# A change to a kernel

A Trainium2 kernel in Tile for eight cores. Each change is traced through the code before it is run; then its result is given, and at the end why.

## The reference

~~~python
import math
import jax, jax.numpy as jnp
from jax import lax
import numpy as np
D_MODEL = 1024
BATCH = 1
SEQ = 512
DEPTH = 2
N_MIXERS = 2
N_A_LAYERS = (DEPTH + 1) // 2
N_B_LAYERS = DEPTH // 2
SSM_GROUP = 16
SSM_GROUPS = D_MODEL // SSM_GROUP
SSM_STATE = 64
N_DIR = 2
DT_MIN = 1e-3
DT_MAX = 1e-1
CONV_WIDTH = 3
MEM_LEN = 256
XATTN_HEADS = 4
XATTN_HEAD_DIM = D_MODEL // XATTN_HEADS
D_FF = 4 * D_MODEL
EPS = 1e-6
kernel_name = "hybrid_s5_shortconv_encoder"
def _rmsnorm(x, g):
    xf = x.astype(jnp.float32)
    y = xf * lax.rsqrt(jnp.mean(xf * xf, axis=-1, keepdims=True) + EPS)
    return (y * g.astype(jnp.float32)).astype(x.dtype)
def _ssm_combine(left, right):
    a_l, b_l = left
    a_r, b_r = right
    return a_r * a_l, a_r * b_l + b_r
def _s5_mixer(h, w_in, lam_re, lam_im, log_dt, b_re, b_im, c_re, c_im, d, w_glu, w_out):
    bsz, seq, _ = h.shape
    f32 = jnp.float32
    u = (h @ w_in).astype(f32).reshape(bsz, seq, SSM_GROUPS, SSM_GROUP)
    u_c = u.transpose(1, 0, 2, 3).astype(jnp.complex64)
    y = d.astype(f32)[None, None] * u
    for r in range(N_DIR):
        lam = lax.complex(lam_re[r].astype(f32), lam_im[r].astype(f32))
        dt = jnp.exp(log_dt[r].astype(f32))[:, None]
        a_bar = jnp.exp(lam * dt)
        b = lax.complex(b_re[r].astype(f32), b_im[r].astype(f32))
        b_bar = ((a_bar - 1.0) / lam)[..., None] * b
        bu = jnp.einsum('gph,lbgh->lbgp', b_bar, u_c)
        if r == 1:
            bu = jnp.flip(bu, axis=0)
        a_seq = jnp.broadcast_to(a_bar[None, None], (seq, 1) + a_bar.shape)
        _, states = lax.associative_scan(_ssm_combine, (a_seq, bu), axis=0)
        if r == 1:
            states = jnp.flip(states, axis=0)
        c = lax.complex(c_re[r].astype(f32), c_im[r].astype(f32))
        y = y + jnp.einsum('ghp,lbgp->blgh', c, states).real
    z = jax.nn.gelu(y.reshape(bsz, seq, D_MODEL))
    z = z * jax.nn.sigmoid(z @ w_glu.astype(f32))
    return (z @ w_out.astype(f32)).astype(h.dtype)
def _short_conv_mixer(h, w_in, conv_w, w_out):
    bcv = h @ w_in
    gate_b, gate_c, v = jnp.split(bcv, 3, axis=-1)
    z = gate_b * v
    pad = CONV_WIDTH // 2
    z = lax.conv_general_dilated(
        z, conv_w[:, None, :].astype(z.dtype), window_strides=(1,),
        padding=[(pad, pad)], dimension_numbers=('NWC', 'WIO', 'NWC'),
        feature_group_count=D_MODEL)
    return (gate_c * z) @ w_out
def _memory_xattn(h, m, w_q, w_kv, w_o):
    bsz, seq, _ = h.shape
    q = (h @ w_q).reshape(bsz, seq, XATTN_HEADS, XATTN_HEAD_DIM)
    k, v = jnp.split(m @ w_kv, 2, axis=-1)
    k = k.reshape(bsz, MEM_LEN, XATTN_HEADS, XATTN_HEAD_DIM)
    v = v.reshape(bsz, MEM_LEN, XATTN_HEADS, XATTN_HEAD_DIM)
    s = jnp.einsum('blnd,bmnd->bnlm', q, k).astype(jnp.float32) * (XATTN_HEAD_DIM ** -0.5)
    p = jax.nn.softmax(s, axis=-1).astype(v.dtype)
    o = jnp.einsum('bnlm,bmnd->blnd', p, v).reshape(bsz, seq, D_MODEL)
    return o @ w_o
def _sq_relu_mlp(h, w1, w2):
    a = jax.nn.relu(h @ w1)
    return (a * a) @ w2
def setup_float32(seed: int = 0) -> dict:
    key = jax.random.key(0)
    ks = iter(jax.random.split(key, 40))
    f32 = jnp.float32
    def nrm(shape, fan_in):
        return jax.random.normal(next(ks), shape, f32) * (fan_in ** -0.5)
    def gain(shape):
        return 1.0 + 0.02 * jax.random.normal(next(ks), shape, f32)
    x = jax.random.normal(next(ks), (BATCH, SEQ, D_MODEL), f32)
    mem = jax.random.normal(next(ks), (BATCH, MEM_LEN, D_MODEL), f32)
    norm_mix = gain((DEPTH, D_MODEL))
    norm_xattn = gain((DEPTH, D_MODEL))
    norm_mem = gain((DEPTH, D_MODEL))
    norm_ffn = gain((DEPTH, D_MODEL))
    norm_final = gain((D_MODEL,))
    na = N_A_LAYERS
    a_w_in = nrm((na, D_MODEL, D_MODEL), D_MODEL)
    ssm_shape = (na, N_DIR, SSM_GROUPS, SSM_STATE)
    a_lambda_re = -0.5 + 0.01 * jax.random.normal(next(ks), ssm_shape, f32)
    a_lambda_im = (math.pi * jnp.arange(SSM_STATE, dtype=f32)
                   + 0.01 * jax.random.normal(next(ks), ssm_shape, f32))
    a_log_dt = jax.random.uniform(next(ks), (na, N_DIR, SSM_GROUPS), f32,
                                  minval=math.log(DT_MIN), maxval=math.log(DT_MAX))
    a_b_re = nrm((na, N_DIR, SSM_GROUPS, SSM_STATE, SSM_GROUP), 2 * SSM_GROUP)
    a_b_im = nrm((na, N_DIR, SSM_GROUPS, SSM_STATE, SSM_GROUP), 2 * SSM_GROUP)
    a_c_re = nrm((na, N_DIR, SSM_GROUPS, SSM_GROUP, SSM_STATE), 2 * SSM_STATE)
    a_c_im = nrm((na, N_DIR, SSM_GROUPS, SSM_GROUP, SSM_STATE), 2 * SSM_STATE)
    a_d = jax.random.normal(next(ks), (na, SSM_GROUPS, SSM_GROUP), f32)
    a_w_glu = nrm((na, D_MODEL, D_MODEL), D_MODEL)
    a_w_out = nrm((na, D_MODEL, D_MODEL), D_MODEL)
    nb = N_B_LAYERS
    b_w_in = nrm((nb, D_MODEL, 3 * D_MODEL), D_MODEL)
    b_conv_w = nrm((nb, CONV_WIDTH, D_MODEL), CONV_WIDTH)
    b_w_out = nrm((nb, D_MODEL, D_MODEL), D_MODEL)
    x_w_q = nrm((DEPTH, D_MODEL, D_MODEL), D_MODEL)
    x_w_kv = nrm((DEPTH, D_MODEL, 2 * D_MODEL), D_MODEL)
    x_w_o = nrm((DEPTH, D_MODEL, D_MODEL), D_MODEL)
    f_w1 = nrm((DEPTH, D_MODEL, D_FF), D_MODEL)
    f_w2 = nrm((DEPTH, D_FF, D_MODEL), D_FF)
    return {"x": x, "mem": mem, "norm_mix": norm_mix, "norm_xattn": norm_xattn,
            "norm_mem": norm_mem, "norm_ffn": norm_ffn, "norm_final": norm_final,
            "a_w_in": a_w_in, "a_lambda_re": a_lambda_re, "a_lambda_im": a_lambda_im,
            "a_log_dt": a_log_dt, "a_b_re": a_b_re, "a_b_im": a_b_im,
            "a_c_re": a_c_re, "a_c_im": a_c_im, "a_d": a_d,
            "a_w_glu": a_w_glu, "a_w_out": a_w_out,
            "b_w_in": b_w_in, "b_conv_w": b_conv_w, "b_w_out": b_w_out,
            "x_w_q": x_w_q, "x_w_kv": x_w_kv, "x_w_o": x_w_o,
            "f_w1": f_w1, "f_w2": f_w2}
def reference_float32(x, mem, norm_mix, norm_xattn, norm_mem, norm_ffn, norm_final,
              a_w_in, a_lambda_re, a_lambda_im, a_log_dt, a_b_re, a_b_im,
              a_c_re, a_c_im, a_d, a_w_glu, a_w_out,
              b_w_in, b_conv_w, b_w_out,
              x_w_q, x_w_kv, x_w_o, f_w1, f_w2):
    h = x
    for i in range(DEPTH):
        hn = _rmsnorm(h, norm_mix[i])
        j = i // N_MIXERS
        if i % N_MIXERS == 0:
            mix = _s5_mixer(hn, a_w_in[j], a_lambda_re[j], a_lambda_im[j], a_log_dt[j],
                            a_b_re[j], a_b_im[j], a_c_re[j], a_c_im[j], a_d[j],
                            a_w_glu[j], a_w_out[j])
        else:
            mix = _short_conv_mixer(hn, b_w_in[j], b_conv_w[j], b_w_out[j])
        h = h + mix
        h = h + _memory_xattn(_rmsnorm(h, norm_xattn[i]), _rmsnorm(mem, norm_mem[i]),
                              x_w_q[i], x_w_kv[i], x_w_o[i])
        h = h + _sq_relu_mlp(_rmsnorm(h, norm_ffn[i]), f_w1[i], f_w2[i])
    return _rmsnorm(h, norm_final)
_drawn_inputs = setup_float32
def setup_float32(seed=0):
    import zlib
    import numpy as np
    out = dict(_drawn_inputs(seed))
    spreads = {}
    factors = {'norm_xattn': 8.0, 'norm_mem': 8.0, 'norm_final': 2.748, 'a_lambda_re': 8.0}
    for name, (base, spread) in spreads.items():
        noise = np.random.default_rng([zlib.crc32(name.encode()), seed]).standard_normal(out[name].shape)
        drawn = base * np.exp(spread * noise) if base else spread * noise
        out[name] = __import__('jax').numpy.asarray(drawn.astype(out[name].dtype))
    for name, factor in factors.items():
        out[name] = (out[name] * factor).astype(out[name].dtype)
    return out
def setup_inputs():
    return {k: jnp.asarray(v).astype(jnp.bfloat16) for k, v in setup_float32(0).items()}
def reference(**inputs):
    out = reference_float32(**{k: v.astype(jnp.float32) for k, v in inputs.items()})
    return jax.tree.map(lambda v: v.astype(jnp.bfloat16), out)
~~~

## The kernel

This version passes the check below. Parts that the changes do not touch are left out, as marked.

~~~python
import math
from concourse import mybir
from concourse import masks
F32, BF16, F16 = mybir.dt.float32, mybir.dt.bfloat16, mybir.dt.float16
AF = mybir.ActivationFunctionType
OP = mybir.AluOpType
AX = mybir.AxisListType
ALL = ("core_a", "core_b", "hbm")
GROUPS = [list(range(8))]
EPS = 1e-6
MAGIC = 12582912.0
TWO_PI = 6.283185
HALF = 256
def input_shard_spec():
    col = (None, None, ALL)
    ssm = (None, None, ALL, None)
    ssm5 = (None, None, ALL, None, None)
    return {
        "x": col, "a_w_in": col, "a_w_glu": col, "a_w_out": col, "b_w_out": col,
        "x_w_o": col, "f_w1": col, "f_w2": (None, ALL, None),
        "x_w_q": (None, None, ("core_a", "core_b")),
        "a_lambda_re": ssm, "a_lambda_im": ssm, "a_log_dt": col,
# ... lines 23 to 27 left out
def kernel(tc, ins, outs):
# ... lines 29 to 34 left out
    with ExitStack() as st:
        cst = st.enter_context(tc.sbuf_pool(name="cst", bufs=1))
        wp = st.enter_context(tc.sbuf_pool(name="wp", bufs=1))
        wk = st.enter_context(tc.sbuf_pool(name="wk", bufs=2))
        ex = st.enter_context(tc.sbuf_pool(name="ex", bufs=2))
        pp = st.enter_context(tc.psum_pool(name="pp", bufs=4))
        s5_scope = tc.sbuf_pool(name="s5", bufs=1)
        s5 = s5_scope.__enter__()
        def mm(shape=None, dt=F32):
            return pp.tile(shape or [128, 512], dt, name="mm", tag="mm", bufs=4)
        def mk(shape=None, dt=F32):
            return pp.tile(shape or [128, 512], dt, name="mk", tag="mk", bufs=1)
        def tr(shape, dt):
            return pp.tile(shape, dt, name="tr", tag="tr", bufs=2)
        def sm(shape, dt=F32):
            return pp.tile(shape, dt, name="sm", tag="sm", bufs=1)
        dma = nc.sync.dma_start
        V, S, G, T = nc.vector, nc.scalar, nc.gpsimd, nc.tensor
        gate = []
        def later(inst):
            for g in gate:
                tc.add_manual_dep(inst.ins, g.ins.name, mybir.DependencyInfo(
                    mybir.DependencyClass.Sync, mybir.DependencyReason.DATA), reason="load behind the exchange")
        def wload(name, src, n, parts=1, which=None, t=None):
            t = t or wp.tile([128, src.shape[0] // 128, n], BF16, name=name)
            v = src.rearrange("(k p) n -> p k n", p=128)
            kk = src.shape[0] // 128 // parts
            for i in which or range(parts):
                later(dma(out=t[:, i * kk:(i + 1) * kk], in_=v[:, i * kk:(i + 1) * kk]))
            return t
        PRE = S.preload_act_table_set
        PRE("natural_log_exp_and_others")
        xs = s5.tile([128, 4, 128], BF16, name="xs")
        gt = cst.tile([128, 128], BF16, name="gt")
        gt2 = cst.tile([128, 128], BF16, name="gt2")
        ldt = cst.tile([128, 2], BF16, name="ldt")
        V.memset(gt[:], 0.0)
        V.memset(gt2[:], 0.0)
        S.dma_start(out=xs[:], in_=ins["x"][0].rearrange("(b p) f -> p b f", p=128))
# ... lines 74 to 79 left out
        br = s5.tile([128, 8, 16], BF16, name="br")
        bi = s5.tile([128, 8, 16], BF16, name="bi")
        cr0 = s5.tile([128, 2, 64], BF16, name="cr0")
        ci0 = s5.tile([128, 2, 64], BF16, name="ci0")
# ... lines 84 to 88 left out
        db = s5.tile([128, 8, 16], BF16, name="db")
# ... lines 90 to 95 left out
        mem = cst.tile([128, 2, 1024], BF16, name="mem")
        w_k, w_v, w_q, w_o, w_1, w_2 = [], [], [], [], [], []
        def load_kv(i):
            load_k(i)
            load_v(i)
        def load_k(i):
            w_k.append(wload(f"w_k{i}", ins["x_w_kv"][i][:, bass.ds(head * 256, 256)], 256))
        def load_v(i):
            w_v.append(wload(f"w_v{i}", ins["x_w_kv"][i][:, bass.ds(head * 256 + 1024, 256)], 256))
        def load_layer(i):
            load_qo(i)
            load_1(i)
            load_2(i)
        def load_qo(i):
            w_q.append(wload(f"w_q{i}", ins["x_w_q"][i], 256))
            w_o.append(wload(f"w_o{i}", ins["x_w_o"][i], 128))
        def load_1(i):
            w_1.append(wload(f"w_1{i}", ins["f_w1"][i], 512, 2))
        def load_2(i):
            w_2.append(wload(f"w_2{i}", ins["f_w2"][i], 1024, 2))
        def warm(n):
            ps = mk()
            for _ in range(n):
                T.matmul(ps[:], idh[:], Zf[:, 0:512], start=True, stop=True)
        ET = mybir.EngineType
        order = tc.manual_schedule(engines={ET.PE, ET.Activation, ET.DVE})
        order.__enter__()
        idf = cst.tile([128, 128], F32, name="idf")
        masks.make_identity(nc, idf[:])
        idb = cst.tile([128, 128], BF16, name="idb")
        V.tensor_copy(idb[:], idf[:])
        idh = cst.tile([128, 128], F16, name="idh")
        V.tensor_copy(idh[:], idf[:])
        oneb = cst.tile([128, 1], BF16, name="oneb")
        V.memset(oneb[:], 1.0)
        epst = cst.tile([128, 1], F32, name="epst")
        V.memset(epst[:], EPS)
        halfpi = cst.tile([128, 1], F32, name="halfpi")
        V.memset(halfpi[:], math.pi / 2)
        ln16 = cst.tile([128, 1], F32, name="ln16")
        V.memset(ln16[:], -math.log(16.0))
        E = s5.tile([128, 18], F32, name="E")
        io = dict(channel_multiplier=0, allow_small_or_imprecise_dtypes=True)
        G.iota(E[0:64, 0:8], [[-1, 8]], base=7, **io)
        G.iota(E[64:128, 0:8], [[1, 8]], base=0, **io)
# ... lines 141 to 143 left out
        K64 = s5.tile([128, 64], F32, name="K64")
        G.iota(K64[:], [[1, 64]], base=0, **io)
        Z = s5.tile([128, 8, 240], F16, name="Z")
        SH = s5.tile([128, 352], F16, name="SH")
        G.memset(SH[:], 0.0)
        Zf = cst.tile([128, 512], F16, name="Zf")
# ... lines 150 to 152 left out
        def allgather(stream, src, dst, pattern):
            with tc.collective(replica_groups=GROUPS, shared_outs=[dst], sems=1, stream=stream) as cc:
                (recv,) = cc.sems
                inc = cc.remote_dma_broadcast_einops(dst, src, remote_sem=recv, repeat=pattern)
                sent.append(cc.last_trigger)
                cc.wait_inc(recv, inc, acquire=[dst])
        def alltoall(stream, src, dst, pattern):
            with tc.collective(replica_groups=GROUPS, shared_outs=[dst], sems=1, stream=stream) as cc:
                (recv,) = cc.sems
                inc = cc.remote_dma_broadcast_einops(dst, src, remote_sem=recv, rearrange=pattern)
                sent.append(cc.last_trigger)
                cc.wait_inc(recv, inc, acquire=[dst])
        def norm_part(half, h, g, tag=""):
            w = h.shape[-1]
            pay = ex.tile([128, w // 2 + w // 128], F32, name=f"pay{half}{tag}", tag=f"pay{half}{tag}", bufs=1 if tag else None)
            sq = wk.tile([128, HALF], BF16, name="sq", tag="sq")
            S.activation(sq[:, 0:w], h, AF.Square)
            V.tensor_scalar(pay[:, 0:w // 2].bitcast(F16), h, g, None, op0=OP.mult)
            return pay, sq, w, tag
        def norm_send(half, part):
            pay, sq, w, tag = part
            nb = w // 128
            ps = sm([128, nb])
            for b in range(nb):
                T.matmul(ps[:, b:b + 1], sq[:, b * 128:(b + 1) * 128], oneb[:], start=True, stop=True)
            (S.copy if tag else V.tensor_copy)(pay[:, w // 2:], ps[:])
            ev = (e2 if tag else ex).tile([128, 8, w // 2 + nb], F32, name=f"ev{half}{tag}", tag=f"ev{half}{tag}", bufs=1)
            allgather(f"s{2 if tag == 'b' else half}", pay[:], ev[:], "R p f -> S p R f")
            return ev
        def send_norm(half, h, g):
            return norm_send(half, norm_part(half, h, g))
        def stats(ssv, nb, *powers, bias=0.0):
            t = wk.tile([128, nb], F32, name="sst", tag="sst", bufs=4)
            V.tensor_reduce(t[:], ssv.rearrange("p r b -> p b r"), axis=AX.X, op=OP.add)
            S.activation(t[:], t[:], AF.Ln, scale=1.0 / 1024, bias=epst[:])
            rs = []
            for power in powers:
                r = wk.tile([128, nb], F32, name="rst", tag="rst", bufs=6)
                S.activation(r[:], t[:], AF.Exp, scale=power, bias=bias)
                rs.append(r)
            return rs if len(rs) > 1 else rs[0]
        def rows(r, nb, name, ps=None):
            ps = tr([128, nb, 128], F32) if ps is None else ps
            for b in range(nb):
                T.transpose(ps[:, b, :], r[:, b:b + 1].to_broadcast([128, 128]), idf[:])
            t = wk.tile([128, HALF], F32, name=name, tag=name)[:, 0:nb * 128]
            S.activation(t, ps[:].rearrange("p b t -> p (b t)"), AF.Copy)
            return t
        def gathered(ps, w, rhs, n=8, col=slice(0, 128)):
            for k in range(n):
                T.matmul(ps, w[:, k, col], rhs(k), start=(k == 0), stop=(k == n - 1))
        def gains(src, name, alloc=None):
            gps = (alloc or tr)([128, 128], BF16)
            T.transpose(gps[:], src[:], idb[:])
            t = cst.tile([128, 128], F32, name=name)
            (S.copy if alloc else V.tensor_copy)(t[:], gps[:])
            return t
        xps = tr([128, 4, 128], BF16)
# ... lines 211 to 214 left out
        h = [cst.tile([128, HALF], F32, name=f"h{c}") for c in range(2)]
        g_mix = [gc0[:, 32:33], gc0[:, 33:34]]
        evx = []
        dt = s5.tile([128, 8], F32, name="dt")
        xsq = wk.tile([128, 128], BF16, name="xsq", tag="xsq")
        for c in range(2):
            pay = ex.tile([128, HALF // 2 + 2], F32, name=f"pay{c}", tag=f"pay{c}")
# ... lines 222 to 224 left out
            ev = ex.tile([128, 8, HALF // 2 + 2], F32, name=f"ev{c}", tag=f"ev{c}", bufs=1)
            allgather(f"s{c}", pay[:], ev[:], "R p f -> S p R f")
            evx.append(ev)
            if c == 0:
                S.activation(dt[:], gc0[:, 64:72], AF.Exp)
        warm(8)
        gate[:] = sent[-2:]
        later(dma(out=mem[:], in_=ins["mem"][0].rearrange("(b p) f -> p b f", p=128)))
# ... lines 233 to 236 left out
        wk1 = wp.tile([128, 8, 256], BF16, name="w_k1")
        b_in = wp.tile([128, 3, 8, 128], BF16, name="b_in")
        b_out = None
        def b_in_load(s_):
            later(dma(out=b_in[:, s_], in_=ins["b_w_in"][0][:, bass.ds(pid * 128 + s_ * 1024, 128)].rearrange("(k p) n -> p k n", p=128)))
        lre, lim = gc0[:, 0:8], gc0[:, 8:16]
        sc = lambda n, w: s5.tile([128, 8, w], F32, name=n)
        s8 = lambda n: s5.tile([128, 8], F32, name=n)
# ... lines 245 to 249 left out
        alp = s5.tile([128, 8], F32, name="alp")
        tau = s5.tile([128, 8], F32, name="tau")
# ... lines 252 to 255 left out
        ang = s5.tile([128, 8, 18], F32, name="ang")
        rnd = s5.tile([128, 8, 18], F32, name="rnd")
# ... lines 258 to 262 left out
        Cre = s5.tile([128, 8, 16], F16, name="Cre")
        nCim = s5.tile([128, 8, 16], F16, name="nCim")
# ... lines 265 to 267 left out
        aang = s5.tile([128, 8, 18], F32, name="aang")
        S.activation(aang[:], ang[:], AF.Abs)
        S.activation(cosp[:], aang[:], AF.Sin, scale=-TWO_PI, bias=halfpi[:])
        rot = s5.tile([128, 8, 64], F32, name="rot")
        rrd = s5.tile([128, 8, 64], F32, name="rrd")
# ... lines 273 to 277 left out
        CZ = s5.tile([128, 2, 2, 8, 16], F16, name="CZ")
        G.memset(CZ[:], 0.0)
        are, aim = [s5.tile([128, 8, 16], F16, name=n) for n in ("are", "aim")]
        ar1, ai1 = s5.tile([128, 8], F32, name="ar1"), s5.tile([128, 8], F32, name="ai1")
# ... lines 282 to 288 left out
        areX, aimX = [s5.tile([128, 7, 8, 16], F16, name=n) for n in ("areX", "aimX")]
# ... lines 290 to 301 left out
        def cmul(eng, o_re, o_im, xr, xi, yr, yi, shape, tag, neg=False, mid=None):
            t = []
            for n in range(2):
                big = s5.tile([128, 2, (4 if eng is G else 7) if len(shape) == 4 else 8] + shape[2:], F16, name=f"{tag}{n}", tag=f"{tag}{n}", bufs=1)[:, :, 0:shape[1]]
                t += [big[:, 0], big[:, 1]]
            eng.tensor_tensor(t[0], xr, yr, op=OP.mult)
            eng.tensor_tensor(t[1], xi, yi, op=OP.mult)
            eng.tensor_tensor(o_re, t[0], t[1], op=OP.add if neg else OP.subtract)
            if mid:
                mid()
            eng.tensor_tensor(t[2], xr, yi, op=OP.mult)
            eng.tensor_tensor(t[3], xi, yr, op=OP.mult)
            return eng.tensor_tensor(o_im, t[2], t[3], op=OP.subtract if neg else OP.add)
        Bre = s5.tile([128, 8, 16], F16, name="Bre")
        Bim = s5.tile([128, 8, 16], F16, name="Bim")
        q3 = lambda t: t[:].unsqueeze(2).to_broadcast([128, 8, 16])
        PRE("natural_log_exp_and_others")
        sx = s5.tile([128, 4], F32, name="sx")
        rsx = s5.tile([128, 4], F32, name="rsx")
# ... lines 321 to 325 left out
        dec = s5.tile([128, 8, 64], F32, name="dec")
# ... lines 327 to 335 left out
        T.transpose(cps[:, 1, :], ci0[:].rearrange("q r p -> q (r p)"), idb[:])
        warm(6)
        S.activation(Cre[:], cps[:, 0, :].rearrange("q (g h) -> q g h", g=8), AF.Copy)
        S.activation(nCim[:], cps[:, 1, :].rearrange("q (g h) -> q g h", g=8), AF.Copy, scale=-1.0)
        rx = [rows(rsx[:, 2 * c:2 * c + 2], 2, "rb") for c in range(2)]
        usb = s5.tile([128, 8, 64], F16, name="usb")
        def put_u():
            for c in range(2):
                V.tensor_tensor(usb[:, :, c * 32:(c + 1) * 32].rearrange("p j k -> p k j"),
                                psu[c][:, 0:HALF].rearrange("p (k j) -> p k j", j=8),
                                rx[c][:].rearrange("p (k j) -> p k j", j=8), op=OP.mult)
# ... lines 347 to 349 left out
        WTre = s5.tile(sh4, F16, name="WTre")
        WTim = s5.tile(sh4, F16, name="WTim")
        Cr = s5.tile(sh4, F16, name="Cr")
        nCi = s5.tile(sh4, F16, name="nCi")
        def cpart(gs, eng=G, tag="pt", mid=None):
            cmul(eng, Cr[:, gs], nCi[:, gs], pw(are, 8, gs), pw(aim, 8, gs), vec(Cre, gs), vec(nCim, gs),
                 [128, gs.stop - gs.start, 8, 16], tag, neg=True, mid=mid)
        gs = slice(7, 8)
        last_g = cmul(G, WTre[:, gs], WTim[:, gs], pw(are, 0, gs), pw(aim, 0, gs), vec(Bre, gs), vec(Bim, gs), [128, 1, 8, 16], "pt")
        gs = slice(0, 7)
        cmul(V, WTre[:, gs], WTim[:, gs], areX[:], aimX[:], vec(Bre, gs), vec(Bim, gs), [128, 7, 8, 16], "rv", mid=put_u)
        dg = s5.tile([128, 8, 16], BF16, name="dg")
# ... lines 362 to 369 left out
        def win(t):
            ps = mm([128, 8, 128], F16)
            for g in range(8):
                T.transpose(ps[:, g, :], t[:, g].rearrange("p j h -> p (j h)"), idh[:])
            o = s5.tile([128, 8, 128], F16, name=f"Win{len(Win)}")
            Win.append(o)
            return o, ps
# ... lines 377 to 379 left out
        sinr = s5.tile([128, 8, 64], F16, name="sinr")
        cosr = s5.tile([128, 8, 64], F16, name="cosr")
# ... lines 382 to 389 left out
        U = s5.tile([128, 8, 64], F16, name="U")
        o, psW = win(WTim)
        def copies():
            V.tensor_copy(U[:], psU[:])
            V.tensor_copy(o[:], psW[:])
# ... lines 395 to 397 left out
        for n in range(2):
            ps = mm([128, 8, 64])
            for g in range(8):
                T.matmul(ps[0:64, g, 1:64], Win[n][:, g, 0:64], U[:, g, 0:63], start=True, stop=True)
                T.matmul(ps[64:128, g, 1:64], Win[n][:, g, 64:128], U[:, g, 63:0:-1], start=True, stop=True)
            o = s5.tile([128, 8, 64], F16, name=f"w16{n}")
            G.memset(o[:, :, 0:1], 0.0)
            S.copy(o[:, :, 1:64], ps[:, :, 1:64])
            w16.append(o)
        memT = cst.tile([128, 8, 256], BF16, name="memT")
# ... lines 408 to 413 left out
        psF = mm([128, 2, 8, 16])
        T.matmul(psF[:, 0], idb[:], dg[:], start=True, stop=False)
        for r in range(2):
            for g in range(8):
                for n, wt in enumerate((WTre, WTim)):
                    T.matmul(psF[:, r, g, :], wt[:, g].rearrange("p j h -> p (j h)"), CZ[:, r, n, g, :],
                             start=(r == 1 and n == 0), stop=(n == 1 and (r == 1 or g == 7)))
        warm(5)
        PRE("gelu_apprx_tanh_and_others")
        Fs = s5.tile([128, 2, 8, 16], F16, name="Fs")
        S.activation(Fs[:], psF[:], AF.Copy)
        s3 = [128, 8, 64]
        ta = lambda n, dt_=F16: s5.tile(s3, dt_, name=n, tag=n, bufs=1)
# ... lines 427 to 432 left out
        tt(wr[:], p1[:], p2[:], op=OP.add)
        tt(p3[:], w16[1][:], cosr[:], op=OP.mult)
        tt(wi[:], p3[:], p4[:], op=OP.subtract)
        hr, hi_ = ta("hr"), ta("hi")
        f2 = lambda t: t[:].rearrange("p g k -> p (g k)")
        V.tensor_tensor_scan(f2(hr), f2(dec), f2(wr), 0.0, op0=OP.mult, op1=OP.add)
        V.tensor_tensor_scan(f2(hi_), f2(dec), f2(wi), 0.0, op0=OP.mult, op1=OP.add)
        sr, si = ta("sr"), ta("si")
        q1, q2, q3_, q4 = ta("p1"), ta("p2"), ta("p3"), ta("p4")
        for gs in (slice(0, 4), slice(4, 8)):
            tt(q1[:, gs], hr[:, gs], cosr[:, gs], op=OP.mult)
            tt(q2[:, gs], hi_[:, gs], sinr[:, gs], op=OP.mult)
            tt(q3_[:, gs], hr[:, gs], sinr[:, gs], op=OP.mult)
            tt(q4[:, gs], hi_[:, gs], cosr[:, gs], op=OP.mult)
            for o_, a_, b_, op_ in ((sr, q1, q2, OP.subtract), (si, q3_, q4, OP.add)):
                tt(o_[0:64, gs], a_[0:64, gs], b_[0:64, gs], op=op_)
                tt(o_[64:128, gs, ::-1], a_[64:128, gs], b_[64:128, gs], op=op_)
        g_mem = [gc[:, 16:24], gc[:, 24:32]]
        g_xat = [gc[:, 34:35], gc[:, 35:36]]
        g_ffn = [gc[:, 36:37], gc[:, 37:38]]
        g_fin = gc[:, 38:39]
        mh = ml = None
        def gained(i, ks, low=False):
            for k in ks:
                S.activation(mh[:, k, :], memT[:, k, :], AF.Copy, scale=g_mem[i][:, k:k + 1])
                if low:
                    lows(i, (k,))
        def lows(i, ks):
            for k in ks:
                V.scalar_tensor_tensor(ml[:, k, :], memT[:, k, :], g_mem[i][:, k:k + 1], mh[:, k, :], op0=OP.mult, op1=OP.subtract)
        def new_gained():
            nonlocal mh
            mh = wk.tile([128, 8, 256], F16, name="mh", tag="mh", bufs=1)
        def new_low():
            nonlocal ml
            ml = wk.tile([128, 8, 256], F16, name="ml", tag="ml", bufs=1)
        kv = [tuple(cst.tile([128, 2, 256], F16, name=f"{n}{i}") for n in ("kh", "kl", "vv")) for i in range(2)]
        kps, vps = {}, {}
        def k_mm(i, d, low):
            if not low:
                kps[d] = (mk if d == 0 else tr)([128, 256], F32)
            for k in range(8):
                T.matmul(kps[d][:], w_k[i][:, k, d * 128:(d + 1) * 128], (ml if low else mh)[:, k, :],
                         start=(k == 0 and not low), stop=(k == 7 and low))
        def k_out(i, d):
            kh, kl, vv = kv[i]
            kf = wk.tile([128, 256], F32, name="kf", tag="kf")
            V.tensor_tensor(kf[:], kps[d][:], rmb[:], op=OP.mult)
            S.activation(kh[:, d, :], kf[:], AF.Copy)
            with tc.issue_after(sent[-1].ins):
                G.tensor_tensor(kl[:, d, :], kf[:], kh[:, d, :], op=OP.subtract)
        def v_mm(i, b, ks=range(8)):
            if ks[0] == 0:
                vps[b] = (mm if i == 0 else mk)([128, 256])
            for k in ks:
                T.matmul(vps[b][:], mh[:, k, b * 128:(b + 1) * 128], w_v[i][:, k, :], start=(k == 0), stop=(k == 7))
        def v_out(i, b):
            S.activation(kv[i][2][:, b, :], vps[b][:], AF.Copy, scale=rm[:, b:b + 1])
        M = s5.tile([128, 8, 128], F16, name="M")
        for j4 in range(2):
            ps = mm([128, 4, 8, 16])
            for jj in range(4):
                j = j4 * 4 + jj
                T.matmul(ps[:, jj], SH[:, 112 + (7 - j) * 16:240 + (7 - j) * 16], Fs[:, 0], start=True, stop=False)
                T.matmul(ps[:, jj], SH[:, 112 - j * 16:240 - j * 16], Fs[:, 1], start=False, stop=True)
            S.activation(M[:].rearrange("p g (j h) -> p j g h", j=8)[:, j4 * 4:(j4 + 1) * 4], ps[:], AF.Copy)
        new_gained()
        new_low()
        gained(0, range(2))
        warm(3)
        zT = s5.tile([64, 8, 8, 16], F16, name="zT")
        for g4 in range(2):
            ps = mm([64, 4, 128])
            for gg in range(4):
                g = g4 * 4 + gg
                T.matmul(ps[:, gg, :], U[:, g, :], M[:, g, :], start=True, stop=False)
                for s_, c_ in ((sr, Cr), (si, nCi)):
                    T.matmul(ps[:, gg, :], s_[:, g, :], c_[:, g].rearrange("p j h -> p (j h)"), start=False, stop=(s_ is si))
            S.activation(zT[:, :, g4 * 4:(g4 + 1) * 4, :].rearrange("k j g h -> k g j h"), ps[:].rearrange("k g (j h) -> k g j h", j=8), AF.Gelu_apprx_tanh)
        gained(0, range(2, 8))
        warm(2)
        zps = tr([128, 8, 64], F16)
        for j in range(8):
            T.transpose(zps[:, j, :], zT[:, j].rearrange("k g h -> k (g h)"), idh[0:64, 0:64])
        lows(0, range(2))
        z, evz = [], []
        for c in range(2):
            t = cst.tile([128, HALF], F16, name=f"z{c}")
            V.tensor_copy(t[:].rearrange("p (k j) -> p j k", j=8), zps[:, :, c * 32:(c + 1) * 32])
            z.append(t)
            e = ex.tile([128, 8, HALF], F16, name=f"eg{c}", tag=f"eg{c}")
            allgather(f"s{c}", t[:], e[:], "R p f -> S p R f")
            evz.append(e)
        k_mm(0, 0, False)
        k_mm(0, 1, False)
        lows(0, range(2, 8))
        mss = cst.tile([128, 2], F32, name="mss")
        rm = cst.tile([128, 2], F32, name="rm")
        for b in range(2):
            S.activation(WTre[:].bitcast(BF16).rearrange("p g j h -> p (g j h)"), mem[:, b, :], AF.Square, accum_out=mss[:, b:b + 1])
        dgf = cst.tile([128, 128], BF16, name="dgf")
        hf = [cst.tile([128, HALF], F16, name=f"hf{c}") for c in range(2)]
        dgw = cst.tile([128, 3, 128], BF16, name="dgw")
        gate[:] = sent[-2:-1]
        load_v(1)
        evg = []
        for c in range(2):
            ps = mm()
            gathered(ps[:, 0:HALF], w_glu, lambda k: evz[c][:, k, :])
            th = wk.tile([128, HALF], F16, name="th", tag="th")
            S.activation(th[:], ps[:, 0:HALF], AF.Tanh, scale=0.5)
            z2 = ex.tile([128, HALF], F16, name=f"z2{c}", tag=f"pl{c}")
            V.scalar_tensor_tensor(z2[:], th[:], 1.0, z[c][:], op0=OP.add, op1=OP.mult)
            e = ex.tile([128, 8, HALF], F16, name=f"eg{c}", tag=f"eg{c}")
            allgather(f"s{c}", z2[:], e[:], "R p f -> S p R f")
            evg.append(e)
        PRE("natural_log_exp_and_others")
        S.activation(rm[:], mss[:], AF.Ln, scale=1.0 / 1024, bias=epst[:])
        S.activation(rm[:], rm[:], AF.Exp, scale=-0.5)
        v_mm(0, 0)
        v_mm(0, 1)
        v_out(0, 0)
        v_out(0, 1)
        new_gained()
        for k in range(6):
            V.tensor_scalar(mh[:, k, :], memT[:, k, :], g_mem[1][:, k:k + 1], None, op0=OP.mult)
        gained(1, range(6, 8))
        s5_scope.__exit__(None, None, None)
        wp = st.enter_context(tc.sbuf_pool(name="wp1", bufs=1, reuse_waits="tile"))
        e2 = st.enter_context(tc.sbuf_pool(name="e2", bufs=1, reuse_waits="tile"))
        def xattn_send(i, c, fill=None):
            sq = wk.tile([128, HALF], BF16, name="sq", tag="sq")
            S.activation(sq[:], h[c][:], AF.Square)
            fill() if fill else warm(3)
            ps = sm([128, 2])
            for b in range(2):
                T.matmul(ps[:, b:b + 1], sq[:, b * 128:(b + 1) * 128], oneb[:], start=True, stop=True)
            pay = e2.tile([128, 2, 128], F16, name=f"qp{c}", tag=f"qp{c}")
            V.tensor_scalar(pay[:], h[c][:].rearrange("p (e t) -> p e t", e=2), g_xat[i], None, op0=OP.mult)
            rep = e2.tile([128, 4, 2, 65], F32, name=f"qr{c}", tag=f"qr{c}", bufs=1)
            V.tensor_copy(rep[:, :, :, 0:64], pay[:].bitcast(F32).unsqueeze(1).to_broadcast([128, 4, 2, 64]))
            V.tensor_copy(rep[:, :, :, 64:65], ps[:].unsqueeze(1).unsqueeze(3).to_broadcast([128, 4, 2, 1]))
            ev = e2.tile([128, 8, 65], F32, name=f"qe{c}", tag=f"qe{c}", bufs=1)
            alltoall(f"s{c}", rep[:].rearrange("p a e t -> p (a e) t"), ev[:], "R p S f -> S p R f")
            return ev
        gate[:] = sent[-2:-1]
        w_k.append(wload("w_k1", ins["x_w_kv"][1][:, bass.ds(head * 256, 256)], 256, t=wk1))
        rmb = None
        pso = [mm(), mm()]
        def proj(c):
            gathered(pso[c][:, 0:HALF], w_out, lambda k: evg[c][:, k, :])
        def proj_add(c, fill):
            V.scalar_tensor_tensor(h[c][:], pso[c][:, 0:HALF], 0.5, h[c][:], op0=OP.mult, op1=OP.add)
            return xattn_send(0, c, fill)
        def keys():
            nonlocal rmb
            rmb = rows(rm, 2, "rmb")
            k_mm(0, 0, True)
        proj(0)
        qe = [proj_add(0, lambda: proj(1))]
        qe.append(proj_add(1, keys))
        k_mm(0, 1, True)
        k_out(0, 0)
        k_out(0, 1)
        gate[:] = sent[-1:]
        b_in_load(0)
        b_in_load(1)
        def b_out_load():
            nonlocal b_out
            b_out = wload("b_out", ins["b_w_out"][0], 128)
        def attention(i, qe, kv):
            kh, kl, vv = kv
            p_, out_ = [], []
            def start(c):
                return stats(qe[c][:, :, 64:65], 1, -0.5, bias=ln16[:])
            def query(c):
                ps = mm([128, 2, 128])
                for d in range(2):
                    for k in range(8):
                        T.matmul(ps[:, d, :], w_q[i][:, k, d * 128:(d + 1) * 128], qe[c][:, k, 0:64].bitcast(F16), start=(k == 0), stop=(k == 7))
                return ps
            def split(ps):
                qh = wk.tile([128, 2, 128], F16, name="qh", tag="qh")
                ql = wk.tile([128, 2, 128], F16, name="ql", tag="ql")
                S.activation(qh[:], ps[:], AF.Copy)
                V.tensor_tensor(ql[:], ps[:], qh[:], op=OP.subtract)
                return qh, ql
            def scores(q):
                qh, ql = q
                ps = mm()
                n = 0
                for a_, b_ in ((qh, kh), (qh, kl), (ql, kh)):
                    for d in range(2):
                        T.matmul(ps[:, 0:256], a_[:, d, :], b_[:, d, :], start=(n == 0), stop=(n == 5))
                        n += 1
                return ps
            def weights(ps, r16):
                mx = wk.tile([128, 1], F32, name="mx", tag="mx")
                V.reduce_max(mx[:], ps[:, 0:256], axis=AX.X)
                nm = wk.tile([128, 1], F32, name="nm", tag="nm")
                V.scalar_tensor_tensor(nm[:], mx[:], -1.0, r16[:], op0=OP.mult, op1=OP.mult)
                pe = wk.tile([128, 256], F16, name="pe", tag="pe")
                sm_ = wk.tile([128, 1], F32, name="smx", tag="smx")
                S.activation(pe[:], ps[:, 0:256], AF.Exp, scale=r16[:], bias=nm[:], accum_out=sm_[:])
                V.reciprocal(sm_[:], sm_[:])
                pn = wk.tile([128, 256], F16, name="pn", tag="pn")
                V.tensor_scalar(pn[:], pe[:], sm_[:], None, op0=OP.mult)
                return pn
            def turned(pn):
                pt = tr([128, 2, 128], F16)
                for b in range(2):
                    T.transpose(pt[:, b, :], pn[:, b * 128:(b + 1) * 128], idh[:])
                pts = wk.tile([128, 2, 128], F16, name="pts", tag="pts")
                V.tensor_copy(pts[:], pt[:])
                return pts
            def send_o(c, pts):
                ps = mm([128, 2, 128])
                for d in range(2):
                    for b in range(2):
                        T.matmul(ps[:, d, :], vv[:, b, d * 128:(d + 1) * 128], pts[:, b, :], start=(b == 0), stop=(b == 1))
                o = ex.tile([128, 2, 128], F16, name=f"o{c}", tag=f"pl{c}")
                S.activation(o[:], ps[:], AF.Copy)
                e = ex.tile([128, 8, 2, 128], F16, name=f"eg{c}", tag=f"eg{c}")
                allgather(f"s{c}", o[:].rearrange("p d t -> p (d t)"), e[:].rearrange("p r d t -> p r (d t)"), "R p f -> S p R f")
                out_.append(e)
            r0 = start(0)
            warm(1)
            q0 = split(query(0))
            r1 = start(1)
            s0 = scores(q0)
            q1 = query(1)
            pn0 = weights(s0, r0)
            q1 = split(q1)
            v_mm(1, 0, range(4)) if i == 0 else warm(2)
            t0 = turned(pn0)
            s1 = scores(q1)
            send_o(0, t0)
            pn1 = weights(s1, r1)
            v_mm(1, 0, range(4, 8)) if i == 0 else warm(2)
            t1 = turned(pn1)
            if i == 0:
                v_out(1, 0)
            send_o(1, t1)
            return out_
        def xattn_out(i, c, e):
            ps = mm([128, 2, 128])
            for k in range(8):
                T.matmul(ps[:], w_o[i][:, k, :], e[:, (k // 2) * 2:(k // 2) * 2 + 2, k % 2, :], start=(k == 0), stop=(k == 7))
            V.tensor_tensor(h[c][:], ps[:].rearrange("p e t -> p (e t)"), h[c][:], op=OP.add)
        def up(i, c, ev, a, ms):
            for m in ms:
                ps = mm()
                gathered(ps[:, 0:HALF], w_1[i], lambda k: ev[:, k, 0:HALF // 2].bitcast(F16), col=slice(m * 128, (m + 1) * 128))
                rl = wk.tile([128, HALF], F16, name="rl", tag="rl")
                S.activation(rl[:], ps[:, 0:HALF], AF.Relu)
                V.tensor_tensor(a[:, m, :], rl[:], rl[:], op=OP.mult)
        def down(i, c, a, mid={}, lo=0, hi=HALF, tag=""):
            w = hi - lo
            n = 512 // w
            part = e2.tile([128, 8, w], BF16, name=f"pt{c}{tag}", tag=f"pt{c}{tag}", bufs=1)
            for f2_ in range(8 // n):
# ... lines 694 to 704 left out
                elif f2_ % 2:
                    V.tensor_copy(dst, ps[:])
                else:
                    S.activation(dst, ps[:], AF.Copy)
            rv = e2.tile([128, 8, w], BF16, name=f"rv{c}{tag}", tag=f"rv{c}{tag}", bufs=1)
            alltoall(f"s{c + (lo > 0)}", part[:], rv[:], "R p S f -> S p R f")
            return rv
        def mlp_sum(rv, w=HALF):
            ps = mm()
            for r in range(8):
                T.matmul(ps[:, 0:w], idb[:], rv[:, r, :], start=(r == 0), stop=(r == 7))
            return ps
        def mlp_add(c, ps, r2, lo=0, hi=HALF, dst=None):
            w = hi - lo
            t = wk.tile([128, HALF], F32, name="mt", tag="mt")
            V.tensor_tensor(t[:, 0:w], ps[:, 0:w], r2[:, lo:hi], op=OP.mult)
            V.tensor_tensor(h[c][:, lo:hi] if dst is None else dst, t[:, 0:w], h[c][:, lo:hi], op=OP.add)
        def mlp_out(c, rv, r2, lo=0, hi=HALF, dst=None):
            mlp_add(c, mlp_sum(rv, hi - lo), r2, lo, hi, dst)
        def attn_ffn(i, qe):
# ... lines 725 to 734 left out
            if i == 0:
                v_mm(1, 1)
            else:
                warm(3)
            ev.append(norm_send(0, part))
            if i == 0:
                v_out(1, 1)
            xattn_out(i, 1, oe[1])
            part = norm_part(1, h[1][:], g_ffn[i])
            if i == 0:
                k_mm(1, 0, False)
            else:
                warm(3)
            ev.append(norm_send(1, part))
            if i == 0:
# ... lines 750 to 753 left out
                lows(1, range(4, 8))
            else:
                warm(1)
            a = [e2.tile([128, 4, HALF], BF16, name="a", tag="a", bufs=2) for c in range(2)]
            st0 = stats(ev[0][:, :, HALF // 2:], 2, -1.0)
# ... lines 759 to 766 left out
            up(i, 1, ev[1], a[1], range(1, 4))
            mlp_out(0, rv0, r20, dst=hf[0][:] if i else None)
            return a[1], st1
        zc = cst.tile([128, 514], F16, name="zc")
        G.memset(zc[:, 0:1], 0.0)
        G.memset(zc[:, 513:514], 0.0)
        def conv_in(ps, ev, s_, ks=range(8)):
            w = ps.shape[-1]
            for k in ks:
                T.matmul(ps, b_in[:, s_, k, :], ev[:, k, 0:w // 2].bitcast(F16), start=(k == 0), stop=(k == 7))
        def conv_z(v, b, r, lo):
            w = v.shape[-1]
            vr = wk.tile([128, HALF], F32, name="vr", tag="vr")
            V.tensor_tensor(vr[:, 0:w], v, r, op=OP.mult)
            V.tensor_tensor(zc[:, 1 + lo:1 + lo + w], b, vr[:, 0:w], op=OP.mult)
        def conv(c):
            ps = mm()
            for t_ in range(3):
                o = c * HALF + t_
                T.matmul(ps[:, 0:HALF], dgw[:, t_, :], zc[:, o:o + HALF], start=(t_ == 0), stop=(t_ == 2))
            return ps
        def conv_send(c, ps):
            zp = ex.tile([128, HALF], F16, name=f"zp{c}", tag=f"pl{c}")
            V.tensor_tensor(zp[:], ps[:, 0:HALF], gcs[c][:], op=OP.mult)
            e = ex.tile([128, 8, HALF], F16, name=f"eg{c}", tag=f"eg{c}")
            allgather(f"s{c}", zp[:], e[:], "R p f -> S p R f")
            ecv.append(e)
        ecv = []
        gcs = [wk.tile([128, HALF], F32, name="gcc", tag="gcc") for _ in range(2)]
# ... lines 796 to 798 left out
        def send_first():
            evc[0] = norm_send(0, part)
# ... lines 801 to 806 left out
        pa = norm_part(1, h[1][:, 0:128], g_mix[1], "a")
        k_mm(1, 0, True)
        conv_in(psv[:, 0:HALF], evc[0], 2, range(4))
        ea = norm_send(1, pa)
# ... lines 811 to 818 left out
        conv_in(psb[:, 0:HALF], evc[0], 0, range(6, 8))
        ra_, rag = stats(ea[:, :, 64:], 1, -1.0, -0.5)
        k_out(1, 0)
        conv_z(psv[:, 0:HALF], psb[:, 0:HALF], ra, 0)
        psa = mm()
        conv_in(psa[:, 0:128], ea, 2)
        conv_in(psa[:, 128:256], ea, 0)
        ra = rows(ra_, 1, "rc")
        psg = mm()
        conv_in(psg[:, 0:HALF], evc[0], 1)
        conv_z(psa[:, 0:128], psa[:, 128:256], ra, HALF)
        rb_, rbg = stats(eb[:, :, 64:], 1, -1.0, -0.5)
        V.tensor_tensor(gcs[0][:], psg[:, 0:HALF], rb, op=OP.mult)
        conv_send(0, conv(0))
        psb = mm()
        conv_in(psb[:, 0:128], eb, 2)
        rb = rows(rb_, 1, "rc")
        conv_in(psb[:, 128:256], eb, 0)
        rag = rows(rag, 1, "rd")
        conv_z(psb[:, 0:128], psb[:, 128:256], rb, HALF + 128)
        psg = mm()
        conv_in(psg[:, 0:128], ea, 1)
        V.tensor_tensor(gcs[1][:, 0:128], psg[:, 0:128], rag, op=OP.mult)
        rbg = rows(rbg, 1, "rd")
        conv_in(psg[:, 128:256], eb, 1)
        V.tensor_tensor(gcs[1][:, 128:256], psg[:, 128:256], rbg, op=OP.mult)
        conv_send(1, conv(1))
        qe = []
        for c in range(2):
            ps = mm()
            gathered(ps[:, 0:HALF], b_out, lambda k: ecv[c][:, k, :])
            V.tensor_tensor(h[c][:], ps[:, 0:HALF], h[c][:], op=OP.add)
            qe.append(xattn_send(1, c, lambda: k_mm(1, 1, c == 1)))
        k_out(1, 1)
        gate[:] = sent[-1:]
        load_2(1)
        def fin_part(hf):
            sq = wk.tile([128, HALF], BF16, name="sq", tag="sq")[:, 0:hf.shape[-1]]
            S.activation(sq, hf, AF.Square)
            return hf, sq
        def fin_send(c, part, lo, hi):
            hf, sq = part
            nb = (hi - lo) // 128
            pt = tr([128, nb, 128], F32)
            for b in range(nb):
                T.matmul(pt[:, b, :], hf[:, b * 128:(b + 1) * 128], dgf[:], start=True, stop=True)
            ps = sm([128, nb])
            for b in range(nb):
                T.matmul(ps[:, b:b + 1], sq[:, b * 128:(b + 1) * 128], oneb[:], start=True, stop=True)
            pay = ex.tile([128, 65 * nb], F32, name=f"fp{c}{lo}", tag=f"fp{c}{lo}", bufs=1)
            V.tensor_copy(pay[:, 0:64 * nb].bitcast(F16), pt[:].rearrange("p b f -> p (b f)"))
            S.copy(pay[:, 64 * nb:], ps[:])
            ev = e2.tile([128, 8, 65 * nb], F32, name=f"fe{c}{lo}", tag=f"fe{c}{lo}", bufs=1)
            allgather(f"s{c + (lo > 0)}", pay[:], ev[:], "R p f -> S p R f")
            return ev
        def emit(c, ev, lo, b, r, eng):
            tag = "pt0" if c == 0 else "pt1a" if lo == 0 else "rv1b"
            w = HALF if c == 0 else 128
            if (c, lo) not in outs_:
                outs_[c, lo] = e2.tile([128, 8, w], BF16, name=tag, tag=tag, bufs=1)[:].rearrange("p r (b f) -> p (r b) f", f=128)
            ot = outs_[c, lo][:, b * 8:(b + 1) * 8, :]
            src = ev[:, :, b * 64:(b + 1) * 64].bitcast(F16)
            if eng is V:
                V.tensor_scalar(ot, src, r[:, b:b + 1], None, op0=OP.mult)
            else:
                S.activation(ot, src, AF.Copy, scale=r[:, b:b + 1])
            t0 = c * HALF + lo + b * 128
            dma(out=out[0, t0:t0 + 128, :], in_=ot.rearrange("p r f -> p (r f)"))
        outs_ = {}
        a1, st1 = attn_ffn(1, qe)
        part0 = fin_part(hf[0][:])
        evf = {}
        def send_first():
            evf[0] = fin_send(0, part0, 0, HALF)
        rva = down(1, 1, a1, {}, 0, 128, "a")
        rvb = down(1, 1, a1, {0: send_first}, 128, HALF, "b")
        r21 = rows(st1, 2, "rb")
        mlp_out(1, rva, r21, 0, 128, hf[1][:, 0:128])
        ea = fin_send(1, fin_part(hf[1][:, 0:128]), 0, 128)
        r0 = stats(evf[0][:, :, 128:], 2, -0.5)
        mlp_out(1, rvb, r21, 128, HALF, hf[1][:, 128:HALF])
        eb = fin_send(1, fin_part(hf[1][:, 128:HALF]), 128, HALF)
        emit(0, evf[0], 0, 1, r0, S)
        ra = stats(ea[:, :, 64:], 1, -0.5)
        emit(0, evf[0], 0, 0, r0, V)
        emit(1, ea, 0, 0, ra, V)
        rb = stats(eb[:, :, 64:], 1, -0.5)
        emit(1, eb, 128, 0, rb, V)
        order.__exit__(None, None, None)
~~~

## The check

Each version is built for the chip and then run in the instruction-level simulator with its race detector on. The run must end, and the outputs must be finite and agree with the reference within bounds. A version can fail by a data race, a semaphore race, a deadlock, NaN or inf, wrong values, a read of memory that it has not written, or a refusal by the build. The simulator fills memory that was never written with NaN and refuses most reads of bytes that still belong to an earlier tile. Tile gives a tile its slot at its first write; tiles of one tag take their slots in the order in which the code first writes them, while other ready work may be reordered; a deadlock over slots is found when the kernel is built.

## Change 1, to the kernel above

~~~diff
--- before.py
+++ after.py
@@ -451,7 +451,7 @@
         g_xat = [gc[:, 34:35], gc[:, 35:36]]
         g_ffn = [gc[:, 36:37], gc[:, 37:38]]
         g_fin = gc[:, 38:39]
-        mh = ml = None
+        mh = ml = mh0 = None
         def gained(i, ks, low=False):
             for k in ks:
                 S.activation(mh[:, k, :], memT[:, k, :], AF.Copy, scale=g_mem[i][:, k:k + 1])
@@ -460,9 +460,9 @@
         def lows(i, ks):
             for k in ks:
                 V.scalar_tensor_tensor(ml[:, k, :], memT[:, k, :], g_mem[i][:, k:k + 1], mh[:, k, :], op0=OP.mult, op1=OP.subtract)
-        def new_gained():
+        def new_gained(pool):
             nonlocal mh
-            mh = wk.tile([128, 8, 256], F16, name="mh", tag="mh", bufs=1)
+            mh = pool.tile([128, 8, 256], F16, name="mh", tag="mh", bufs=1)
         def new_low():
             nonlocal ml
             ml = wk.tile([128, 8, 256], F16, name="ml", tag="ml", bufs=1)
@@ -485,7 +485,7 @@
             if ks[0] == 0:
                 vps[b] = (mm if i == 0 else mk)([128, 256])
             for k in ks:
-                T.matmul(vps[b][:], mh[:, k, b * 128:(b + 1) * 128], w_v[i][:, k, :], start=(k == 0), stop=(k == 7))
+                T.matmul(vps[b][:], (mh if i else mh0)[:, k, b * 128:(b + 1) * 128], w_v[i][:, k, :], start=(k == 0), stop=(k == 7))
         def v_out(i, b):
             S.activation(kv[i][2][:, b, :], vps[b][:], AF.Copy, scale=rm[:, b:b + 1])
         M = s5.tile([128, 8, 128], F16, name="M")
@@ -496,7 +496,7 @@
                 T.matmul(ps[:, jj], SH[:, 112 + (7 - j) * 16:240 + (7 - j) * 16], Fs[:, 0], start=True, stop=False)
                 T.matmul(ps[:, jj], SH[:, 112 - j * 16:240 - j * 16], Fs[:, 1], start=False, stop=True)
             S.activation(M[:].rearrange("p g (j h) -> p j g h", j=8)[:, j4 * 4:(j4 + 1) * 4], ps[:], AF.Copy)
-        new_gained()
+        new_gained(wk)
         new_low()
         gained(0, range(2))
         warm(3)
@@ -549,17 +549,17 @@
         PRE("natural_log_exp_and_others")
         S.activation(rm[:], mss[:], AF.Ln, scale=1.0 / 1024, bias=epst[:])
         S.activation(rm[:], rm[:], AF.Exp, scale=-0.5)
+        mh0 = mh
         v_mm(0, 0)
-        v_mm(0, 1)
+        k_mm(0, 0, True)
         v_out(0, 0)
-        v_out(0, 1)
-        new_gained()
+        s5_scope.__exit__(None, None, None)
+        wp = st.enter_context(tc.sbuf_pool(name="wp1", bufs=1, reuse_waits="tile"))
+        e2 = st.enter_context(tc.sbuf_pool(name="e2", bufs=1, reuse_waits="tile"))
+        new_gained(e2)
         for k in range(6):
             V.tensor_scalar(mh[:, k, :], memT[:, k, :], g_mem[1][:, k:k + 1], None, op0=OP.mult)
         gained(1, range(6, 8))
-        s5_scope.__exit__(None, None, None)
-        wp = st.enter_context(tc.sbuf_pool(name="wp1", bufs=1, reuse_waits="tile"))
-        e2 = st.enter_context(tc.sbuf_pool(name="e2", bufs=1, reuse_waits="tile"))
         def xattn_send(i, c, fill=None):
             sq = wk.tile([128, HALF], BF16, name="sq", tag="sq")
             S.activation(sq[:], h[c][:], AF.Square)
@@ -587,11 +587,10 @@
         def keys():
             nonlocal rmb
             rmb = rows(rm, 2, "rmb")
-            k_mm(0, 0, True)
+            k_mm(0, 1, True)
         proj(0)
         qe = [proj_add(0, lambda: proj(1))]
         qe.append(proj_add(1, keys))
-        k_mm(0, 1, True)
         k_out(0, 0)
         k_out(0, 1)
         gate[:] = sent[-1:]
@@ -656,19 +655,20 @@
                 allgather(f"s{c}", o[:].rearrange("p d t -> p (d t)"), e[:].rearrange("p r d t -> p r (d t)"), "R p f -> S p R f")
                 out_.append(e)
             r0 = start(0)
-            warm(1)
             q0 = split(query(0))
             r1 = start(1)
             s0 = scores(q0)
             q1 = query(1)
             pn0 = weights(s0, r0)
             q1 = split(q1)
-            v_mm(1, 0, range(4)) if i == 0 else warm(2)
+            v_mm(0, 1) if i == 0 else warm(2)
             t0 = turned(pn0)
             s1 = scores(q1)
+            if i == 0:
+                v_out(0, 1)
             send_o(0, t0)
             pn1 = weights(s1, r1)
-            v_mm(1, 0, range(4, 8)) if i == 0 else warm(2)
+            v_mm(1, 0) if i == 0 else warm(2)
             t1 = turned(pn1)
             if i == 0:
                 v_out(1, 0)
@@ -838,9 +838,9 @@
         conv_z(psb[:, 0:128], psb[:, 128:256], rb, HALF + 128)
         psg = mm()
         conv_in(psg[:, 0:128], ea, 1)
-        V.tensor_tensor(gcs[1][:, 0:128], psg[:, 0:128], rag, op=OP.mult)
         rbg = rows(rbg, 1, "rd")
         conv_in(psg[:, 128:256], eb, 1)
+        V.tensor_tensor(gcs[1][:, 0:128], psg[:, 0:128], rag, op=OP.mult)
         V.tensor_tensor(gcs[1][:, 128:256], psg[:, 128:256], rbg, op=OP.mult)
         conv_send(1, conv(1))
         qe = []
@@ -898,10 +898,10 @@
         r0 = stats(evf[0][:, :, 128:], 2, -0.5)
         mlp_out(1, rvb, r21, 128, HALF, hf[1][:, 128:HALF])
         eb = fin_send(1, fin_part(hf[1][:, 128:HALF]), 128, HALF)
-        emit(0, evf[0], 0, 1, r0, S)
         ra = stats(ea[:, :, 64:], 1, -0.5)
         emit(0, evf[0], 0, 0, r0, V)
         emit(1, ea, 0, 0, ra, V)
+        emit(0, evf[0], 0, 1, r0, S)
         rb = stats(eb[:, :, 64:], 1, -0.5)
         emit(1, eb, 128, 0, rb, V)
         order.__exit__(None, None, None)
~~~

### Trace

1. The hunks, in order.
 - `mh0 = None` is added beside `mh`, `ml`.
 - `new_gained(pool)` takes `mh` from a given pool, 8 x 256 F16 = 4096 bytes per partition, tag "mh", bufs=1.
 - `v_mm` reads `mh0` for i = 0 and `mh` for i = 1.
 - The first call becomes `new_gained(wk)`.
 - After the `rm` activations: `mh0 = mh`, `v_mm(0, 1)` is replaced by `k_mm(0, 0, True)`, `v_out(0, 1)` leaves, the s5 scope closes before `new_gained(e2)`.
 - `keys` now runs `k_mm(0, 1, True)`; the later call goes.
 - `attention`: `warm(1)` goes, `v_mm(0, 1)` and `v_out(0, 1)` enter, `v_mm(1, 0)` runs whole.
 - The first `gcs[1]` multiply moves below `rows(rbg...)` and `conv_in(psg[:, 128:256], eb, 1)`.
 - `emit(0, evf[0], 0, 1, r0, S)` moves two emits down.

2. Names. `mh0 = mh` is at kernel level and `v_mm` only reads it, so the closure sees the value at call time. The first i = 0 call is `v_mm(0, 0)`, after the assignment. All eight k slices of that tile come from `gained(0, range(2))` and `gained(0, range(2, 8))`, both earlier. The second `new_gained(e2)` rebinds `mh` only, so `mh0` keeps the wk tile. `k_mm(0, *, False)` ran before the rebinding.

3. Could the late `v_mm(0, 1)` read overwritten gains? Formerly the second `mh` reused the wk slot. Now wk gets no second "mh" in the printed code, and `gained(1, range(6, 8))` plus the six `V.tensor_scalar` writes go to e2. Its other operand `w_v[0]` has its own tag, named by `f"w_v{i}"`, so `load_v(1)` does not take its slot. `rm`, used by `v_out(0, 1)`, is in cst and written once through Ln and Exp. The data are intact.

4. `k_mm(0, 0, True)` moved up. It multiplies `w_k[0]` with `ml`, filled by `lows(0, range(0, 2))` and `lows(0, range(2, 8))` before it. It continues `kps[0]` in the single mk bank with start=False, stop at k = 7. Does anything reopen mk in between? `warm` and `v_mm` for i = 1 use mk. Between `k_mm(0, 0, False)` and `k_out(0, 0)` the two xattn_send calls carry fills, so `fill() if fill else warm(3)` never warms; `v_mm(0, 0)` takes an mm bank. The has_written bits of mk therefore stay as this group set them, and the sum accumulates.

5. `k_mm(0, 1, True)` inside `keys`: `kps[1]` holds one of two tr banks, `rows(rm, 2, "rmb")` takes the other and is emptied by its Activation copy. No third tr tile is asked for before `k_out(0, 1)`. `rmb` is set in `keys` before both k_outs. No later ml write precedes it: `lows(1, ...)` belongs to attn_ffn. Closed.

6. Attention, i = 0, mm banks (4). Order: query(0) = A, scores s0 = B, query(1) = C, `v_mm(0, 1)` = D, s1 = fifth, send_o(0) = sixth, send_o(1) = seventh. The fifth needs A, freed by `split(query(0))`, whose Activation copy and Vector subtract precede. The sixth needs B, whose readers are in `weights(s0, r0)`, also earlier. The seventh needs C, read in `split(q1)`. D is read by `v_out(0, 1)`, placed after `scores(q1)`; no earlier PE instruction waits on D being free. No cycle across PE, Activation and Vector queues.

7. Is `vv` complete when `send_o(0, t0)` reads both b? Block 0 is written by `v_out(0, 0)`, block 1 by `v_out(0, 1)` on the line just above `send_o(0, t0)`. The write is traced first, so the matmul depends on it. `v_mm(1, 0)` then opens mk after `k_out(0, 0)` read it; `v_out(1, 0)` empties it before the `v_mm(1, 1)` in attn_ffn. Running eight k in one call gives the same start and stop flags. The removed `warm(1)` only wrote a scratch bank nobody read.

8. The earlier s5 exit. What does the block after it still read? `memT` is cst, and `g_mem` slices `gc`, whose siblings `g_fin` and `g_ffn` serve after the old exit too. Nothing newly placed below the exit reads an s5 name. The new e2 tile may sit on former s5 bytes; `reuse_waits="tile"` makes its first writers wait for those tiles' accessors, all of which are earlier in program order, including the `WTre` scratch Square. No wait points forward.

9. Space. e2 grows by 4096 bytes while wk keeps its "mh". Printed e2 tiles, in bytes: qp 1024, qr 4160, qe 4160, pt0/rv0 8192, the four a/b halves 8192, a 4096, ev1a/ev1b 4160, fe 8320: 42304, now 46400. The known weights come to about 74 KiB, cst about 24, wk about 33, ex about 30. That sum is close to the roughly 208 KiB the Trainium skill gives as usable. The placement of `w_in` and `w_glu` is left out and decides several KiB, as do other omitted tiles. The total cannot be formed, so this stays a residual doubt rather than a finding.

10. The gcs hunk. `rag` is a tag "rd" tile with two buffers; `rbg = rows(rbg, 1, "rd")` takes the other one, whose earlier user must be an already issued multiply. `rag` survives to its moved read. `conv_in` into `psg[:, 128:256]` starts with start=True in the same bank: per the Trainium skill that clears bits, not data, and columns 0:128 are a finished group, so their values remain. Both Vector reads now follow the PE writes of that bank, which Tile orders by bank. `conv(1)` does not read `gcs`; `conv_send` does, afterwards.

11. The emit hunk. The tile `outs_[0, 0]` is now made by the b = 0 emit; both write disjoint rows `b * 8:(b + 1) * 8`. `r0` is one of six rst buffers, and only `ra` and then `rb` follow it, so it is alive. Activation runs ra's Ln and Exp, then this emit, then rb's Ln: its inputs are all earlier arrivals. Tag "pt0" has its previous holder sent and received before. Output rows of the four emits remain 0:128, 128:256, 256:384 and 384:512.

12. Weighing. No race, stale read or cycle was found; arithmetic is unchanged. The riskiest new access is the late `mh0` read in `v_mm(0, 1)`, closed by `new_gained(e2)` giving layer 1 separate bytes. The remaining risk is a space refusal from the extra 4096 bytes, which the printed lines do not establish. The forecast is a pass.

Verdict before the run: it passes the check (chance of passing: 83 in 100).

### Result

The version passed the check.

## Why change 1 passed

A near version gave wrong values:

~~~text
AssertionError: relative error 1.016163e-01 > 2e-2
assert 0.10161633323859849 < 0.02
~~~

From that version to this one (the hunks that bear on the fault; 4 others are left out):

~~~diff
--- before.py
+++ after.py
@@ -461,7 +461,7 @@
             for k in ks:
                 V.scalar_tensor_tensor(ml[:, k, :], memT[:, k, :], g_mem[i][:, k:k + 1], mh[:, k, :], op0=OP.mult, op1=OP.subtract)
-        def new_gained():
+        def new_gained(pool):
             nonlocal mh
-            mh = wk.tile([128, 8, 256], F16, name="mh", tag="mh", bufs=1)
+            mh = pool.tile([128, 8, 256], F16, name="mh", tag="mh", bufs=1)
         def new_low():
             nonlocal ml
@@ -486,5 +486,5 @@
                 vps[b] = (mm if i == 0 else mk)([128, 256])
             for k in ks:
-                T.matmul(vps[b][:], mh[:, k, b * 128:(b + 1) * 128], w_v[i][:, k, :], start=(k == 0), stop=(k == 7))
+                T.matmul(vps[b][:], (mh if i else mh0)[:, k, b * 128:(b + 1) * 128], w_v[i][:, k, :], start=(k == 0), stop=(k == 7))
         def v_out(i, b):
             S.activation(kv[i][2][:, b, :], vps[b][:], AF.Copy, scale=rm[:, b:b + 1])
@@ -550,14 +550,15 @@
         S.activation(rm[:], mss[:], AF.Ln, scale=1.0 / 1024, bias=epst[:])
         S.activation(rm[:], rm[:], AF.Exp, scale=-0.5)
+        mh0 = mh
         v_mm(0, 0)
         k_mm(0, 0, True)
         v_out(0, 0)
-        new_gained()
+        s5_scope.__exit__(None, None, None)
+        wp = st.enter_context(tc.sbuf_pool(name="wp1", bufs=1, reuse_waits="tile"))
+        e2 = st.enter_context(tc.sbuf_pool(name="e2", bufs=1, reuse_waits="tile"))
+        new_gained(e2)
         for k in range(6):
             V.tensor_scalar(mh[:, k, :], memT[:, k, :], g_mem[1][:, k:k + 1], None, op0=OP.mult)
         gained(1, range(6, 8))
-        s5_scope.__exit__(None, None, None)
-        wp = st.enter_context(tc.sbuf_pool(name="wp1", bufs=1, reuse_waits="tile"))
-        e2 = st.enter_context(tc.sbuf_pool(name="e2", bufs=1, reuse_waits="tile"))
         def xattn_send(i, c, fill=None):
             sq = wk.tile([128, HALF], BF16, name="sq", tag="sq")
~~~

The riskiest access is the layer-0 product `v_mm(0, 1)`, which now runs inside `attention`, after `mh` has been rebound and filled with layer-1 gains `g_mem[1]`. It stays right because `mh0 = mh` saves the layer-0 tile before the rebinding and `v_mm` reads `(mh if i else mh0)`. The second tile comes from `new_gained(e2)`, so the one wk slot of tag "mh" keeps its bytes.

The near version has a single `mh`: its `v_mm` reads whatever tile the name holds when called, and `new_gained()` has rebound it already. The late `v_mm(0, 1)` therefore multiplies `w_v[0]` with memory scaled by `g_mem[1]`. Value block 1 of layer 0 comes out finite but wrong, which fits the message: relative error 1.016163e-01 against 2e-2. Tile sees a properly ordered read of the newer tile, so no race is reported.

The deciding rule comes from the code: a Python closure reads a `nonlocal` name at call time. The moved `gcs[1]` multiply and the moved emit leave their operands unchanged, so the error is not theirs. Saving the name while keeping both tiles in wk with bufs=1 was not run; the second tile's slot would then depend on a read issued later, likely a slot deadlock.

On a chip. No chip run of this version is shown, and a pass in the simulator leaves that open.

The trace in hindsight. The forecast was right. Steps 2 and 3 decided it: the closure reads at call time, and wk holds no second "mh", so the layer-0 gains survive until `v_mm(0, 1)`. The e2 sum recounts to 42304, and 46400 with the new 4096 bytes. The run settles the space doubt of step 9, whose rounded pool figures add up to roughly 206 KiB. That is just under the 208 KiB which the step calls close, and the build accepted the version, though figures so rounded could not decide it; that step also left `w_in` and `w_glu` open. Step 7 recounts: `v_out(0, 1)` stands above `send_o(0, t0)`. Step 11's remark on tag "pt0" rests partly on left-out lines of `down` and `attn_ffn`; step 8's on `gc` rests on an unprinted allocation.

To carry over. When a product is moved past a call that rebinds a shared `nonlocal` tile, check which tile the closure will read at its new place, and that the older tile's slot is not needed by the newer one before that read.
